# A change to a kernel

A Trainium2 kernel in raw Bass. Each change is traced through the code before it is run; then its result is given, and at the end why.

## The inputs

From the reference program:

~~~python
D_MODEL = 1024
BATCH = 1
SEQ = 256
DEPTH = 2
D_MLSTM = D_MODEL
N_MLSTM_HEADS = 4
MLSTM_HEAD_DIM = D_MLSTM // N_MLSTM_HEADS
D_CONV = D_MODEL
N_CONV_GROUPS = 8
D_MIX = D_MLSTM + D_CONV
D_IN_PROJ = 2 * D_MLSTM + 2 * D_CONV
MLSTM_CONV_K = 4
CONFORMER_CONV_K = 31
CHUNK = 128
D_FF = 4 * D_MODEL
N_ADA = 6
EPS = 1e-6
DEPTH_2 = 1
MEM_LEN = 256
RMS_EPS = 1e-6
NEG_INF = -1e30
FORCE = 1e6
POOL_WINDOWS = (2, 4, 8, 16)
POOL_GROUPS = len(POOL_WINDOWS)
POOL_GROUP_DIM = D_MODEL // 8
POOL_WIDTH = POOL_GROUPS * POOL_GROUP_DIM
NSA_HEADS = 16
NSA_KV_HEADS = 4
NSA_GROUP = NSA_HEADS // NSA_KV_HEADS
HEAD_DIM = 64
NSA_WIDTH = NSA_HEADS * HEAD_DIM
KV_WIDTH = NSA_KV_HEADS * HEAD_DIM
CMP_LEN = 32
CMP_STRIDE = 16
SEL_BLOCK = 64
N_SELECT = 16
WINDOW = 512
NSA_Q_BLOCK = 64
X_HEADS = 4
X_HEAD_DIM = 128
X_WIDTH = X_HEADS * X_HEAD_DIM
N_BUCKETS = 32
MAX_DISTANCE = 128
PEER_HEADS = 8
N_KEYS = 128
N_EXPERTS = N_KEYS * N_KEYS
PEER_QDIM = 256
PEER_HALF = PEER_QDIM // 2
def setup_inputs(seed=0):
    out = dict(first_inputs(seed))
    for name, value in second_inputs(seed + 1).items():
        if name != "x":
            out[name + "_2"] = value
    return out
def setup_inputs(seed=0):
    import zlib
    import numpy as np
    out = dict(_drawn_inputs(seed))
    spreads = {}
    factors = {'b_conv_m': 5.224,
     'g_mh': 3.716,
     'b_dw': 3.966,
     'g_cn': 2.967,
     'b_cn': 8.0,
     'pe_k_2': 64.0,
     'g_mem_2': 8.0,
     'g_ffn_2': 5.874,
     'rel_bias_2': 3.061,
     'pool_scale_2': 3.895}
    for name, (base, spread) in spreads.items():
        noise = np.random.default_rng([zlib.crc32(name.encode()), seed]).standard_normal(out[name].shape)
        drawn = base * np.exp(spread * noise) if base else spread * noise
        out[name] = __import__('jax').numpy.asarray(drawn.astype(out[name].dtype))
    for name, factor in factors.items():
        out[name] = (out[name] * factor).astype(out[name].dtype)
    return out
~~~

## The kernel

This version passes the check below. Parts that the changes do not touch are left out, as marked.

~~~python
from contextlib import ExitStack
import concourse.bass as bass
import numpy as np
from concourse import mybir
ALU = mybir.AluOpType
ACT = mybir.ActivationFunctionType
AX = mybir.AxisListType
F32 = mybir.dt.float32
U32 = mybir.dt.uint32
P = 128
T = 256
D = 1024
CT = D // P
DEPTH = 2
H = 4
DH = 256
# ... lines 17 to 20 left out
EPS = 1e-6
# ... lines 22 to 30 left out
B_CONV_M, G_MH, B_DW, G_CN, B_CN = 80, 88, 96, 104, 112
W_DW, W_CONV = 120, 368
NPC = 400
NH, G, R, HD = 16, 4, 4, 64
# ... lines 35 to 84 left out
def job_columns(a, name, l, j):
# ... lines 86 to 98 left out
    base = name.rstrip("0123456789")
    j = int(name[len(base):])
    if base in ("pool", "qx", "gm"):
        c = {"pool": 0, "qx": QX0, "gm": GM0}[base] + 256 * j
        return a["w_in_2"][0][:, c:c + 256]
    if base in ("memk", "memv"):
        c = 512 * (base == "memv") + 256 * j
        return a["w_mem_kv_2"][0][:, c:c + 256]
    if base in ("pool_out", "x_out"):
# ... lines 108 to 160 left out
def build_program(nc, a, out):
    ctx = ExitStack()
    with ctx:
        def sb(name, shape, dt=F32):
            return ctx.enter_context(nc.sbuf_tensor(name, shape, dt))
        ring = sb("ring", [P, RING, SLOT])
        xT = sb("xT", [P, CT, T])
        hT = sb("hT", [P, CT, T])
        tmp = sb("tmp", [P, CT, T])
# ... lines 170 to 175 left out
        U = cut(8192).rearrange("p (c t) -> p c t", t=T)
        xc = cut(2048).rearrange("p (c t) -> p c t", t=T)
        qT = cut(2048).rearrange("p (c t) -> p c t", t=T)
        kT = cut(2048).rearrange("p (c t) -> p c t", t=T)
        vtok = cut(2048).rearrange("p (s e) -> p s e", s=2)
# ... lines 181 to 207 left out
        bias = [piece(26624, 2048).rearrange("p (h t) -> p h t", h=NH), piece(28672, 4096).rearrange("p (h t) -> p h t", h=NH)]
# ... lines 209 to 229 left out
        small = sb("small", [P, 3584])
        def small_piece(lo, n, rows=P):
            return small[0:rows, lo:lo + n]
# ... lines 233 to 240 left out
        ident = sb("ident", [P, P])
        ones = sb("ones", [P, P])
        eps_col = sb("eps_col", [P, 1])
        causal = sb("causal", [P, 2, T])
        wpg = small_piece(1504, 512).rearrange("p (g d) -> p g d", g=4)
        pick = small_piece(2048, 512).rearrange("p (h q) -> p h q", h=H)
# ... lines 247 to 249 left out
        gates = small_piece(3328, 256)
        vwide = sb("vwide", [P, T])
        vrow = vwide[0:64, :]
        to_row = sb("to_row", [P, CT, CT])
        fold = to_row[:, CT - 1, :]
        grow = wqkv.rearrange("p m c e -> p (m c e)")[0:H, 0:7 * T].rearrange("p (n t) -> p n t", t=T)
        fgr = grow[:, 0:3, :]
        lrow = grow[:, 3:7, :]
# ... lines 258 to 269 stand in the diff
        bgate = small_piece(448, 96).rearrange("p (s n) -> p s n", s=2)
        has = sb("has", [P, 1])
        cmpv = small_piece(384, 2 * NCMP).rearrange("p (g c) -> p g c", g=2)
        cmpk = small_piece(2560, G * NCMP).rearrange("p (g c) -> p g c", g=G)
        cmp_rows = small_piece(3072, P, 64)
        vc = small_piece(544, 256, NCMP).rearrange("p (g e) -> p g e", g=2)
        pcmp = small_piece(800, 120).rearrange("p (b r c) -> p b r c", b=2, r=R)
        pcmpT = small_piece(920, 512, NCMP).rearrange("p (r t) -> p r t", r=R)
        stat = small_piece(1432, 72).rearrange("p (b n m r) -> p b n m r", b=2, n=3, m=3)
# ... lines 279 to 281 left out
        top_v = small_piece(0, 64).rearrange("p (c k) -> p c k", k=TOPK)
        top_i = small_piece(256, 64).bitcast(U32).rearrange("p (c k) -> p c k", k=TOPK)
        top_f = small_piece(512, 64).rearrange("p (c k) -> p c k", k=TOPK)
        best = small_piece(768, 32).rearrange("p (c k) -> p c k", k=TOPK)
        pos = small_piece(896, 32).bitcast(U32).rearrange("p (c k) -> p c k", k=TOPK)
        half = small_piece(1024, 64).bitcast(U32).rearrange("p (c k) -> p c k", c=2)
        half_f = small_piece(1280, 64).rearrange("p (c k) -> p c k", c=2)
        part = small_piece(1536, 64).rearrange("p (c k) -> p c k", c=2)
# ... lines 290 to 295 stand in the diff
        bias_dram = nc.dram_tensor("bias_dram", (P, NH, 512), F32, kind="Internal").ap()
        pj = [ctx.enter_context(nc.psum_tensor(f"pj{i}", [P, 2, T], F32)) for i in range(2)]
        st = ctx.enter_context(nc.psum_tensor("st", [P, CT, T], F32))
        ms = [ctx.enter_context(nc.psum_tensor(f"ms{i}", [P, 2, T], F32)) for i in range(2)]
        sems = {}
        def sem(name):
            if name not in sems:
                sems[name] = ctx.enter_context(nc.semaphore(name))
            return sems[name]
# ... lines 305 to 333 left out
        def _(sp):
# ... lines 335 to 349 left out
            def load_layer(l):
                if l:
                    sp.wait_ge(sem("head_done"), H * l)
# ... lines 353 to 358 left out
                sp.dma_start(wvT, a["wvT"][l].rearrange("p (c d) -> p c d", d=DH)).then_inc(sem("wg_in"), 16)
# ... lines 360 to 374 left out
        def _(pool):
            nc.gpsimd.memset(ident[:, :], 0.0).then_inc(sem("pool_c"), 1)
            nc.gpsimd.memset(causal[:, :, :], 0.0).then_inc(sem("pool_c"), 1)
            nc.gpsimd.memset(pick[:, :, :], 0.0).then_inc(sem("pool_c"), 1)
            nc.gpsimd.memset(to_row[:, :, :], 0.0)
            nc.gpsimd.memset(bg[:, :], 0.0)
# ... lines 381 to 386 stand in the diff
                                    pattern=[[-1, P]], channel_multiplier=1)
            nc.gpsimd.affine_select(out=causal[:, :, :], in_=causal[:, :, :], compare_op=ALU.is_ge, fill=NEG, base=0,
# ... lines 389 to 394 stand in the diff
                                        pattern=[[-1, 2 * H]], channel_multiplier=1).then_inc(sem("pool_c"), 1)
            for n in range(4):
                i = nc.gpsimd.affine_select(out=pick[:, :, :], in_=pick[:, :, :], compare_op=ALU.not_equal, fill=1.0, base=-32 * n,
                                            pattern=[[-1, H], [0, P]], channel_multiplier=1)
                if n < 3:
# ... lines 400 to 404 left out
            nc.gpsimd.affine_select(out=has[:, :], in_=has[:, :], compare_op=ALU.is_ge, fill=0.0, base=-(CMP_LEN - 1),
                                    pattern=[[0, 1]], channel_multiplier=1)
# ... lines 407 to 415 left out
            pool.wait_ge(sem("head_done"), H * DEPTH)
# ... lines 417 to 422 left out
            pool.dma_start(bias_dram.rearrange("p h u -> h p u"), bias_w[0:NH, :].unsqueeze(1).broadcast_to([NH, P, 512])).then_inc(sem("bias_out"), 16)
            pool.wait_ge(sem("bias_out"), 16)
            for s in range(2):
                n = P * (s + 1)
                src = bass.AP(tensor=bias_dram.tensor, offset=255 - P * s, ap=[[NH * 512 - 1, P], [512, NH], [1, n]])
                pool.dma_start(bias[s], src).then_inc(sem("toeplitz_in"), 16)
# ... lines 429 to 459 left out
        def _(pe):
            bank = 0
            emptied = {"proj_drained": 0, "merge_drained": 0}
            emptied_at = []
            def take_bank(by="proj_drained", other=False):
                nonlocal bank
                if bank >= 2 and not other:
                    pe.wait_ge(sem(emptied_at[bank - 2][0]), emptied_at[bank - 2][1])
# ... lines 468 to 475 left out
            def row_of(lo, r, k):
                return pick[lo:lo + k, r, :]
# ... lines 478 to 483 left out
            def spread_x():
# ... lines 485 to 487 left out
                nc.tensor.matmul(ms[1][:, 0, :], ones[:, :], x_diag, start=True, stop=True).then_inc(sem("x_spread"), 1)
            def keep_awake(b, n):
                for _ in range(n):
                    nc.tensor.matmul(b, ones[:, :], causal[:, 0, :], start=True, stop=True)
            def norm_pair(n, mem=None):
# ... lines 493 to 502 left out
                nc.tensor.matmul(ms[0][:, 0, :], ones[:, :], y_diag, start=True, stop=True).then_inc(sem("y_spread"), 1)
# ... lines 504 to 565 left out
            for l in range(DEPTH):
# ... lines 567 to 581 left out
                drained = bank
                pe.wait_ge(sem("wqkv_in"), 16 * (l + 1))
                def heads_of(m, src, ready=None):
                    for h in range(H):
# ... lines 586 to 592 left out
                        i.then_inc(sem("qkv_made"), 1)
                for hp in range(2):
                    for s in range(2):
                        if s == 0:
                            pe.wait_ge(sem("proj_drained"), drained - 2 * (1 - hp))
# ... lines 598 to 603 left out
                        i.then_inc(sem("qkv_made"), 1)
# ... lines 605 to 614 left out
                pe.wait_ge(sem("proj_drained"), bank)
# ... lines 616 to 627 left out
                if l:
                    take_bank(other=True)
                    wide_tile(("w_in", l, 4), 1, st[:, 0:2, :])
                    b = take_bank()
                    for n in range(2):
                        mem_half("memk1", n, b)
# ... lines 634 to 651 stand in the diff
                            i = nc.tensor.matmul(ms[1][:, s, t0:T], kT[:, 2 * h + d, P * s:P * s + P], qT[:, 2 * h + d, t0:T],
                                                 start=(d == 0), stop=(d == 1))
                    i.then_inc(sem("scores_made"), 1)
                    z = ("w_in", l, 5 + h)
                    if h < 3:
# ... lines 657 to 666 stand in the diff
                                                 start=(s == 0), stop=(s == 1))
# ... lines 668 to 696 stand in the diff
                pe.wait_ge(sem("var_inverse"), 2 * l + 1)
                for h in range(H):
                    q = 32 * (h % 2)
                    i = nc.tensor.matmul(st[:, 2 * (h % 2) + h // 2, :], row_of(q, h // 2, 32), vwide[q:q + 32, :], start=True, stop=True)
                i.then_inc(sem("hm_spread"), 1)
# ... lines 702 to 708 stand in the diff
                        if j == 0 and half:
                            pe.wait_ge(sem("mix_ready"), CT * l + k - 7)
                        elif j == 0 and k % 2 == 0:
                            pe.wait_ge(sem("mlstm_ready"), 4 * l + k // 2 + 1)
                        i = nc.tensor.matmul(b[:, 0, :], w[:, k, :], U[:, 8 + k, :], start=(k == 0), stop=(k == 15))
                    if half:
                        i.then_inc(sem("slot_used"), 1)
                begun = [take_bank(), take_bank()]
# ... lines 717 to 725 stand in the diff
                    q = c // 2
                    i = nc.tensor.matmul(ms[0][32 * q:32 * q + 32, 0, :], to_rows(c % 2), tmp[:, c, :], start=(c % 2 == 0), stop=(c % 2 == 1))
                i.then_inc(sem("var_made"), 1)
                take_bank(other=True)
                begun.append(ms[1])
                out_half(2, begun[2], 0)
                pe.wait_ge(sem("var_inverse"), 2 * l + 2)
                for c in range(CT):
                    at = 2 * (c % 4) + c // 4
                    q = 32 * (at // 2)
                    i = nc.tensor.matmul(st[:, at, :], row_of(q, at % 2, 32), vwide[q:q + 32, :], start=True, stop=True)
# ... lines 737 to 748 left out
                for j in range(16):
# ... lines 750 to 762 left out
                    if j == 1:
                        pe.wait_ge(sem("proj_drained"), hidden)
# ... lines 765 to 771 left out
            def columns(name, src, by="proj_drained", k_tiles=CT, tiles=(0, 1), last=True):
# ... lines 773 to 904 left out
            def fill(name):
# ... lines 906 to 1017 left out
        def _(act):
            steps = 0
            def link(i):
                nonlocal steps
                steps += 1
                i.then_inc(sem("act_step"), 1)
                act.wait_ge(sem("act_step"), steps)
            norms = 0
            bank = 0
            qkv = 0
            stds = 1
            def std_x():
# ... lines 1030 to 1032 left out
                nc.scalar.activation(x_inv, x_pos, ACT.Sqrt, bias=eps_col[:, 0:1], scale=1.0 / D).then_inc(sem("x_std"), 1)
            def norm_pair(n):
                act.wait_ge(sem("sums_kept"), n + 1)
                nc.scalar.activation(y_inv, y_sum, ACT.Sqrt, bias=eps_col[:, 0:1], scale=1.0 / D).then_inc(sem("y_std"), 1)
# ... lines 1037 to 1044 left out
            for c in range(CT):
                nc.scalar.activation(tmp[:, c, :], xT[:, c, :], ACT.Square).then_inc(sem("x_squared"), 1)
# ... lines 1047 to 1049 left out
            nc.scalar.activation(x_rstd, ms[1][:, 0, :], ACT.Sqrt, bias=eps_col[:, 0:1], scale=1.0 / D).then_inc(sem("x_std"), 1)
            act.wait_ge(sem("params_in"), 16)
            def drain(dst, func, n=2, job=None, other=None):
                nonlocal bank, qkv
                if job:
                    act.wait_ge(sem("slot_used"), job_at[job] + 1)
                else:
                    qkv += 1
                    act.wait_ge(sem("qkv_made"), qkv)
                i = nc.scalar.activation(dst, (other or pj[bank % 2])[:, 0:n, :], func)
                i.then_inc(sem("proj_drained"), 1)
                bank += 1
                return i
            h_tiles = 0
            def finish_h(l, shift):
                nonlocal h_tiles
                for c in range(CT):
                    h_tiles += 1
                    act.wait_ge(sem("h_scaled"), h_tiles)
                    nc.scalar.activation(hT[:, c, :], hT[:, c, :], ACT.Identity, bias=modc[:, l, shift + c:shift + c + 1]).then_inc(sem("h_ready"), 1)
            def drain_y(l, which, c, job, other=None):
# ... lines 1071 to 1074 left out
                nc.scalar.activation(y[:, c, :], src, ACT.Copy, scale=mod_scale[:, l, which, c:c + 1]).then_inc(sem("y_kept"), 1)
                if c > 1:
                    act.wait_ge(sem("y_summed"), CT * n + c)
                nc.scalar.activation(y_sq if c else y_acc, src, ACT.Square).then_inc(sem("proj_drained"), 1)
                bank += 1
                act.wait_ge(sem("y_kept"), CT * n + c + 1)
                nc.scalar.activation(yg_sq if c else yg_acc, y[:, c, :], ACT.Square).then_inc(sem("y_squared"), 1)
            def drain_u(l, js, other=None):
                for j in js:
                    drain(U[:, 2 * j:2 * j + 2, :], ACT.Sigmoid if j >= 12 or 4 <= j < 8 else ACT.Copy, job=("w_in", l, j), other=other)
            def keep_mem(dst, name):
                act.wait_ge(sem("slot_used"), job_at[(name, 2, 0)] + 1)
                return nc.scalar.copy(dst, st[:, 0:2, :])
            for l in range(DEPTH):
                finish_h(l, 0)
                if l == 0:
                    nc.scalar.activation(gsum[:, 0:1], eps_col[:, :], ACT.Sigmoid)
                if l:
                    keep_mem(kxT[:, 0:2, :], "memk0")
# ... lines 1094 to 1101 stand in the diff
                    if h == 1:
                        drain_u(l, W_IN_ORDER[11:12])
                        act.wait_ge(sem("wvg_made"), l + 1)
                        nc.scalar.copy(wvg, ms[0][:, 0, 0:64]).then_inc(sem("wvg_kept"), 1)
                    if h:
                        drain(qT[:, 2 * h - 2:2 * h, :], ACT.Copy)
                drain(qT[:, 6:8, :], ACT.Copy)
                for h in range(H):
                    drain(kT[:, 2 * h:2 * h + 2, :], ACT.Copy)
                act.wait_ge(sem("gates_made"), l + 1)
                nc.scalar.activation(gates[:, :], ms[0][:, 0, :], ACT.Identity, bias=bg[:, 0:1]).then_inc(sem("gates_kept"), 1)
                act.wait_ge(sem("qkv_made"), 12 * (l + 1))
                act.wait_ge(sem("fg_moved"), l + 1)
                link(nc.scalar.activation(fgr[:, 0, :], ms[0][0:H, 1, :], ACT.Copy))
                link(nc.scalar.activation(fgr[:, 1, :], fgr[:, 0, :], ACT.Abs))
# ... lines 1117 to 1145 stand in the diff
                    act.wait_ge(sem("gn_centred"), 4 * l + b + 1)
                    nc.scalar.activation(tmp[:, 2 * b:2 * b + 2, :], U[:, 16 + 2 * b:18 + 2 * b, :], ACT.Square).then_inc(sem("gn_squared"), 1)
                act.wait_ge(sem("var_made"), 2 * l + 2)
                nc.scalar.activation(vwide[:, :], ms[0][:, 0, :], ACT.Sqrt, bias=eps_col[:, 0:1], scale=1.0 / P).then_inc(sem("var_std"), 1)
                for c in range(CT):
                    if c % 2 == 0:
                        act.wait_ge(sem("gn_scaled"), 4 * l + c // 2 + 1)
                    nc.scalar.activation(U[:, 16 + c, :], U[:, 16 + c, :], ACT.Silu, bias=pc[:, l, B_CN + c:B_CN + c + 1],
                                         scale=pc[:, l, G_CN + c:G_CN + c + 1]).then_inc(sem("mix_ready"), 1)
# ... lines 1155 to 1162 left out
                for j in range(16):
# ... lines 1164 to 1166 left out
                    nc.scalar.activation(link_dst, link_dst, ACT.Square).then_inc(sem("proj_drained"), 1)
                    bank += 1
                act.wait_ge(sem("mod_kept"), 4 if l == 0 else 5)
                for c in range(CT):
                    drain_y(l, 3, c, ("w_ff2", l, 2 * c + 1))
                    if l == 0 and c == 3:
# ... lines 1173 to 1175 left out
                        nc.scalar.activation(mstat[:, 1, :], mstat[:, 0, :], ACT.Sqrt, bias=eps_col[:, 0:1], scale=1.0 / D).then_inc(sem("mem_std"), 1)
# ... lines 1177 to 1182 left out
                    if l == DEPTH - 1 and c == 1:
                        act.wait_ge(sem("mem_turned"), 2)
                        nc.scalar.copy(bias_w[0:NH, 0:T], ms[1][0:NH, 0, :]).then_inc(sem("bias_rows"), 1)
                norm_pair(2 * l + 1)
            def drain2(dst, name, func=ACT.Copy, shape=None):
# ... lines 1188 to 1193 left out
                return nc.scalar.activation(dst, src, func).then_inc(sem("proj_drained"), 1)
# ... lines 1195 to 1197 left out
            def keep_keys(m, name):
# ... lines 1199 to 1203 left out
                i.then_inc(sem("proj_drained"), 1)
# ... lines 1205 to 1208 left out
            act.wait_ge(sem("proj_drained"), bank)
# ... lines 1210 to 1226 left out
            nc.scalar.copy(cmpv[:, :, :].rearrange("p g c -> p (g c)"), ms[0][:, 0, 32:32 + 2 * NCMP]).then_inc(sem("cmp_kept"), 1)
            drain2(qxT[:, 0:2, :], "qx0")
            act.wait_ge(sem("bgate_made"), 1)
            nc.scalar.activation(bgate[:, :, :].rearrange("p s n -> p (s n)"), pj[bank_of()][:, 0, 0:96], ACT.Sigmoid).then_inc(sem("proj_drained"), 1)
# ... lines 1231 to 1233 left out
            nc.scalar.copy(vc[:, :, :].rearrange("p g e -> p (g e)"), ms[1][0:NCMP, 1, :]).then_inc(sem("cmp_kept"), 1)
            turned = 0
            def keep_fill(name):
# ... lines 1237 to 1240 left out
                elif name == "mix":
                    for m in range(2):
# ... lines 1243 to 1246 left out
                        i.then_inc(sem("proj_drained"), 1)
                        bank += 1
                    act.wait_ge(sem("proj_drained"), bank)
# ... lines 1250 to 1254 left out
                else:
                    j = int(name[4:])
                    drain2(poolT[:, 2 * j:2 * j + 2, :], name)
                    if j == 1:
                        act.wait_ge(sem("proj_drained"), bank)
# ... lines 1260 to 1276 left out
            for u, (g, s) in enumerate(UNITS):
# ... lines 1278 to 1280 left out
                if g != "x":
                    turned += 1
                    act.wait_ge(sem("turned"), turned)
                    nc.scalar.copy(pcmpT[0:nb, :, :].rearrange("p r t -> p (r t)"), spare[0:nb, :]).then_inc(sem("spare_kept"), 1)
                for m in range(1 if g == "x" else 2):
                    for j in range(2 if g == "x" else s + 1):
# ... lines 1287 to 1289 left out
                        if g == "x" and j == 0:
                            nc.scalar.copy(dst, spare).then_inc(sem("spare_kept"), 1)
                            continue
                        nc.scalar.copy(dst, pj[bank_of()][:, :, :].rearrange("p a t -> p (a t)")).then_inc(sem("proj_drained"), 1)
                        bank += 1
                act.wait_ge(sem("spare_kept"), u + 1)
                act.wait_ge(sem("proj_drained"), bank)
# ... lines 1297 to 1307 left out
                i.then_inc(sem("proj_drained"), 1)
                bank += 1
                act.wait_ge(sem("proj_drained"), bank)
# ... lines 1311 to 1314 left out
            def keep_query(j):
                nonlocal bank
                act.wait_ge(sem("slot_used"), job_at[(f"peer_q{j}", 2, 0)] + 1)
                nc.scalar.copy(qpT[:, 2 * j:2 * j + 2, :], pj[bank_of()][:, :, :]).then_inc(sem("qp_kept"), 1)
                act.wait_ge(sem("qp_kept"), j + 2)
                act.sem_inc(sem("proj_drained"), 1)
                bank += 1
            def keep_scores(j):
                act.wait_ge(sem("sub_scores"), j + 2)
                nc.scalar.copy(s_sb[:, j].rearrange("p c t -> p (c t)"), ms[j % 2][:, :, :].rearrange("p a t -> p (a t)")).then_inc(sem("sub_scores_kept"), 1)
# ... lines 1325 to 1332 left out
            def diagonals(g):
                first, size = GROUPS[g]
                act.wait_ge(sem("wgt_ready"), g + 1)
                for m in range(first, first + size):
# ... lines 1337 to 1339 left out
                    nc.scalar.activation(diag[:, m % NDIAG, :], ident[:, :], ACT.Copy, scale=wgt[:, u, k:k + 1]).then_inc(sem("diag_ready"), 1)
            for s in range(2):
                act.wait_ge(sem("acc_made"), s + 1)
                link(nc.scalar.activation(h_tok[:, s, :], acc[:, s, :], ACT.Square, accum_out=mstat[:, 0, s:s + 1]))
                nc.scalar.activation(mstat[:, 1, s:s + 1], mstat[:, 0, s:s + 1], ACT.Sqrt, bias=eps_col[:, 0:1], scale=1.0 / D).then_inc(sem("row_std"), 1)
                if s:
                    gate_exp(0)
                for hf in range(2):
                    act.wait_ge(sem("tok_turned"), 2 * s + hf + 1)
                    nc.scalar.copy(hT[:, 4 * hf:4 * hf + 4, P * s:P * s + P], pj[bank_of()][:, :, :].rearrange("p a t -> p (a t)").rearrange("p (c t) -> p c t", t=P)).then_inc(sem("hp_ready"), 1)
                    act.wait_ge(sem("hp_ready"), 2 * s + hf + 1)
                    act.sem_inc(sem("proj_drained"), 1)
# ... lines 1352 to 1359 left out
                act.sem_inc(sem("proj_drained"), 1)
                bank += 1
                act.wait_ge(sem("sub_scores"), s + 1)
                nc.scalar.copy(s_sb[:, 0, 2 * s:2 * s + 2, :], ms[0][:, s, :].rearrange("p (q t) -> p q t", q=2)).then_inc(sem("sub_scores_kept"), 1)
            def final_std(s):
                act.wait_ge(sem("v_used"), (2 * PH - 1 + s) * TOPK)
                link(nc.scalar.activation(h_tok[:, s, :], acc[:, s, :], ACT.Square, accum_out=mstat[:, 0, s:s + 1]))
                nc.scalar.activation(mstat[:, 1, s:s + 1], mstat[:, 0, s:s + 1], ACT.Sqrt, bias=eps_col[:, 0:1], scale=1.0 / D).then_inc(sem("row_std"), 1)
# ... lines 1368 to 1390 left out
            nc.scalar.activation(mstat[:, 1, 1:2], mstat[:, 0, 1:2], ACT.Sqrt, bias=mstat[:, 1, 0:1], scale=1.0 / D).then_inc(sem("row_std"), 1)
        @block.vector
        def _(dve):
# ... lines 1394 to 1400 left out
            def link(i):
                dve.wait_ge(sem("dve_step"), count(i))
# ... lines 1403 to 1445 left out
            def norm_pair(n, then):
# ... lines 1447 to 1461 left out
                for c in range(CT):
                    dve.wait_ge(sem("dve_step"), scaled[c])
                    nc.vector.tensor_tensor(xT[:, c, :], xT[:, c, :], y[:, c, :], ALU.add).then_inc(sem("x_ready"), 1)
# ... lines 1465 to 1481 left out
            def long_conv(l, pair, taps=range(KC)):
# ... lines 1483 to 1487 left out
                dve.wait_ge(sem("proj_drained"), 60 * l + (2 * pair + 2 if pair < 3 else 16))
# ... lines 1489 to 1491 left out
            def short_conv(l):
                dve.wait_ge(sem("proj_drained"), 60 * l + 10)
# ... lines 1494 to 1497 left out
            def ada_tile(w, at=None):
                nonlocal ada_at
                at = ada_at if at is None else at
                nc.vector.tensor_tensor_reduce(w, w, c_act, 1.0, 0.0, ALU.mult, ALU.add, mod_sum[:, at:at + 1]).then_inc(sem("ada_used"), 1)
# ... lines 1502 to 1506 left out
            def first_h(c):
# ... lines 1508 to 1510 left out
                nc.vector.scalar_tensor_tensor(hT[:, c, :], xT[:, c, :], mod_scale[:, 0, 0, c:c + 1], x_rstd, ALU.mult, ALU.mult).then_inc(sem("h_scaled"), 1)
            def ada_chunks(count_):
                first = (ada_at - ADA_FIRST) // 2
                for n in range(first, first + count_):
                    dve.wait_ge(sem(f"ada_full{n % ADA_BUFS}"), 16 * (n // ADA_BUFS + 1))
                    for m in range(2):
                        ada_tile(ada_in[:, n % ADA_BUFS, m, :])
# ... lines 1518 to 1549 left out
            for l in range(DEPTH):
# ... lines 1551 to 1556 left out
                link(nc.vector.scalar_tensor_tensor(lrow[:, 0, :], fgr[:, 0, :], 0.0, fgr[:, 2, :], ALU.min, ALU.subtract))
                link(nc.vector.tensor_tensor_scan(lrow[:, 3, :], lrow[:, 0, :], zrow[:, :], 0.0, ALU.add, ALU.add))
                link(nc.vector.tensor_tensor(lrow[:, 2, :], ms[0][0:H, 0, :], lrow[:, 3, :], ALU.subtract))
                link(nc.vector.tensor_tensor_scan(lrow[:, 0, :], lrow[:, 2, :], zrow[:, :], 0.0, ALU.max, ALU.add))
                nc.vector.tensor_scalar(m_rows, lrow[:, 0, :], -1.0, None, ALU.mult)
                nc.vector.tensor_tensor(lrow[:, 1, :], lrow[:, 3, :], lrow[:, 0, :], ALU.add).then_inc(sem("m_ready"), 1)
                if l == 0:
                    long_conv(l, 3, range(KC - 5, KC))
# ... lines 1565 to 1571 stand in the diff
                    dve.wait_ge(sem("w_ready"), hn + 1)
                    dve.wait_ge(sem("scores_made"), hn + 1)
                    for s in range(2):
# ... lines 1575 to 1593 stand in the diff
                def times_z(b):
                    dve.wait_ge(sem("dve_step"), scaled[b])
                    nc.vector.tensor_tensor(U[:, 8 + 2 * b:10 + 2 * b, :], tmp[:, 2 * b:2 * b + 2, :], U[:, 8 + 2 * b:10 + 2 * b, :],
                                            ALU.mult).then_inc(sem("mlstm_ready"), 1)
                scaled = []
                for b in range(4):
                    for c in (2 * b, 2 * b + 1):
                        i = nc.vector.scalar_tensor_tensor(tmp[:, c, :], tmp[:, c, :], col(l, G_MH, c), st[:, 2 * (b % 2) + b // 2, :], ALU.mult, ALU.mult)
# ... lines 1602 to 1605 left out
                for b in range(4):
                    dve.wait_ge(sem("gn_summed"), 4 * l + b + 1)
                    lo = (2 * b + 4) % CT
                    nc.vector.scalar_tensor_tensor(U[:, 16 + 2 * b:18 + 2 * b, :], st[:, lo:lo + 2, :], -1.0 / P, U[:, 16 + 2 * b:18 + 2 * b, :],
                                                   ALU.mult, ALU.add).then_inc(sem("gn_centred"), 1)
                dve.wait_ge(sem("var_std"), 2 * l + 2)
                nc.vector.reciprocal(vwide[:, :], vwide[:, :]).then_inc(sem("var_inverse"), 1)
                for b in range(4):
                    dve.wait_ge(sem("gn_spread"), 4 * l + b + 1)
                    nc.vector.tensor_tensor(U[:, 16 + 2 * b:18 + 2 * b, :], U[:, 16 + 2 * b:18 + 2 * b, :], st[:, 2 * b:2 * b + 2, :], ALU.mult).then_inc(sem("gn_scaled"), 1)
# ... lines 1616 to 1645 left out
            dve.wait_ge(sem("proj_drained"), GATE_BANK - 5)
            both_halves(k2T[0])
            dve.wait_ge(sem("proj_drained"), GATE_BANK - 3)
# ... lines 1649 to 1651 left out
            dve.wait_ge(sem("proj_drained"), GATE_BANK)
# ... lines 1653 to 1655 left out
            def merge(job, tiles, branch, how):
# ... lines 1657 to 1666 left out
                nc.vector.tensor_tensor(dst, dst, g, ALU.add).then_inc(sem("merge_drained"), 1)
# ... lines 1668 to 1693 left out
            def probabilities(u):
# ... lines 1695 to 1698 left out
                if g == "x":
                    link(nc.vector.reciprocal(sv[:, 2, 1, :], sv[:, 1, 1, :]))
                    nc.vector.tensor_tensor(pb[:, 0], pb[:, 0], sv[:, 2, 1, :].unsqueeze(2).broadcast_to([P, R, T]), ALU.mult).then_inc(sem("probs_ready"), 1)
# ... lines 1702 to 1744 left out
            for j in range(2):
                for k in range(2):
                    done = ("half_slot", 2 + j + 1, MERGE_BANKS[8 + 2 * j + k]) if k == 0 else ("slot_used", job_at[(f"x_out{j}", 2, 0)] + 1, MERGE_BANKS[8 + 2 * j + k])
# ... lines 1748 to 1766 left out
            def ids_of(u, at, n):
# ... lines 1768 to 1780 left out
                nc.vector.scalar_tensor_tensor(ids[:, TOPK * u + at:TOPK * u + at + n], part[:, 0, lo:hi], float(P), part[:, 1, lo:hi],
                                               ALU.mult, ALU.add).then_inc(sem("ids_ready"), 1)
# ... lines 1783 to 1861 left out
~~~

## The check

Each version is built for the chip and then run in the instruction-level simulator with its race detector on. The run must end, and the outputs must be finite and agree with the reference within bounds. A version can fail by a data race, a semaphore race, a deadlock, NaN or inf, wrong values, a read of memory that it has not written, or a refusal by the build. The simulator fills memory that was never written with NaN and refuses most reads of bytes that still belong to an earlier tile.

## Change 1, to the kernel above

~~~diff
--- before.py
+++ after.py
@@ -258,12 +258,14 @@
         ada_first = region[:, 0:16384].rearrange("p (j m d) -> p j m d", j=PAIRS, d=D)
         zrow = small_piece(3072, 256, H)
         m_rows = small_piece(1536, 256, H)
-        en_rows = small[32:32 + H, 1792:2048]
+        rows_at = small_piece(2560, 64, H)
+        en_rows = small_piece(1792, 256, 64)
+        den = small_piece(1280, 256, 64)
+        den_eps = small_piece(2624, 256, 64)
+        tiny_col = small_piece(2900, 1)
         rcol = sb("rcol", [P, 2, H])
         wlog = small_piece(0, 512).rearrange("p (s t) -> p s t", s=2)
         sT = small_piece(512, 512).rearrange("p (s t) -> p s t", s=2)
-        en_b = small_piece(1024, 256)
-        den = small_piece(1280, 256)
         pc2 = sb("pc2", [P, 20])
         pe_T = sb("pe_T", [P, 2, CMP_LEN])
         wgn = small_piece(0, 384).rearrange("p (k n) -> p k n", k=CT)
@@ -290,6 +292,7 @@
         ids = small_piece(1792, 256).bitcast(U32)
         gate = small_piece(2048, 256).rearrange("p (u k) -> p u k", k=TOPK)
         gsum = sb("gsum", [P, 2 * PH])
+        v_mean = gsum[:, 8:16]
         dots = small_piece(2304, 256).rearrange("p (u k) -> p u k", k=TOPK)
         wgt = small_piece(2560, 256).rearrange("p (u k) -> p u k", k=TOPK)
         iota16 = sb("iota16", [P, TOPK])
@@ -381,6 +384,8 @@
             nc.gpsimd.memset(ones[:, :], 1.0)
             nc.gpsimd.memset(vwide[:, :], 0.0)
             nc.gpsimd.memset(eps_col[:, :], EPS)
+            nc.gpsimd.memset(tiny_col[:, :], 1e-36)
+            nc.gpsimd.memset(rows_at[:, :], 0.0)
             nc.gpsimd.memset(zrow[:, :], 0.0).then_inc(sem("pool_c"), 1)
             pool.wait_ge(sem("pool_c"), 4)
             nc.gpsimd.affine_select(out=ident[:, :], in_=ident[:, :], compare_op=ALU.not_equal, fill=1.0, base=0,
@@ -389,6 +394,8 @@
                                     pattern=[[-P, 2], [1, T]], channel_multiplier=-1)
             nc.gpsimd.affine_select(out=to_row[:, 0:CT - 1, :], in_=to_row[:, 0:CT - 1, :], compare_op=ALU.not_equal, fill=1.0, base=0,
                                     pattern=[[1, CT - 1], [-1, CT]], channel_multiplier=0)
+            nc.gpsimd.affine_select(out=rows_at.rearrange("p (q c) -> p q c", q=2), in_=rows_at.rearrange("p (q c) -> p q c", q=2),
+                                    compare_op=ALU.not_equal, fill=1.0, base=0, pattern=[[-1, 2], [-2, 32]], channel_multiplier=1)
             for n, at in enumerate((0, 40, 80, 120)):
                 pool.wait_ge(sem("pool_c"), 4 + n)
                 nc.gpsimd.affine_select(out=fold[:, :], in_=fold[:, :], compare_op=ALU.not_equal, fill=1.0, base=-at,
@@ -634,18 +641,26 @@
                 else:
                     wide("w_in", l, [4])
                     keep_awake(st[:, 0, :], 6)
-                pe.wait_ge(sem("rows_ready"), l + 1)
+                pe.wait_ge(sem("m_ready"), l + 1)
                 for s in range(2):
                     i = nc.tensor.transpose(ms[0][:, 0, H * s:H * s + H], lrow[:, 2, P * s:P * s + P], ident[0:H, 0:H])
                 i.then_inc(sem("r_turned"), 1)
+                nc.tensor.matmul(st[0:64, 5, :], rows_at, lrow[:, 1, :], start=True, stop=True).then_inc(sem("r_turned"), 1)
+                def to_rows(r):
+                    return to_row[:, :, :].rearrange("p r c -> p (r c)")[:, CT * r:CT * r + 32]
+                def head_var(h):
+                    q, r = h % 2, h // 2
+                    pe.wait_ge(sem("hm_squared"), H * l + h + 1)
+                    for e in range(2):
+                        i = nc.tensor.matmul(st[32 * q:32 * q + 32, 2, :], to_rows(r), qT[:, 2 * h + e, :], start=(r == 0 and e == 0), stop=False)
+                    return i
                 for h in range(H):
                     hn = l * H + h
                     if h == 0:
                         pe.wait_ge(sem("rcol_kept"), l + 1)
                     else:
                         pe.wait_ge(sem("head_done"), hn)
-                    nc.tensor.matmul(ms[0][:, 0, :], row_of(0, h, H), m_rows, start=True, stop=True)
-                    nc.tensor.matmul(st[:, 2, :], row_of(32, h, H), en_rows, start=True, stop=True).then_inc(sem("rows_spread"), 1)
+                    nc.tensor.matmul(ms[0][:, 0, :], row_of(0, h, H), m_rows, start=True, stop=True).then_inc(sem("rows_spread"), 1)
                     for s in range(2):
                         t0 = P * s
                         for d in range(2):
@@ -657,10 +672,16 @@
                         b = take_bank()
                         wide_tile(z, 0, b)
                     else:
-                        keep_awake(st[:, 0, :], 3)
+                        for done in range(3):
+                            head_var(done)
                     pe.wait_ge(sem("s_ready"), hn + 1)
+                    q, r = h % 2, h // 2
                     for s in range(2):
-                        i = nc.tensor.matmul(st[:, 4, P * s:T], ones[:, :], sT[:, s, P * s:T], start=(s == 0), stop=(s == 1))
+                        i = nc.tensor.matmul(st[32 * q:32 * q + 32, 4, P * s:T], to_rows(r), sT[:, s, P * s:T], start=(r == 0 and s == 0), stop=(r == 1 and s == 1))
+                    if h == 3:
+                        i.then_inc(sem("den_made"), 1)
+                    if h:
+                        pe.wait_ge(sem("hm_squared"), hn)
                     for e in range(2):
                         for s in range(2):
                             i = nc.tensor.matmul(st[:, 6 + e, P * s:T], vtok[:, s, DH * h + P * e:DH * h + P * e + P], sT[:, s, P * s:T],
@@ -668,29 +689,20 @@
                     i.then_inc(sem("num_made"), 1)
                     if h < 3:
                         wide_tile(z, 1, b)
-                for h in range(H):
-                    if h == 3:
-                        keep_awake(ms[1][:, 0, :], 2)
-                    pe.wait_ge(sem("head_done"), l * H + h + 1)
-                    for e in range(2):
-                        i = nc.tensor.matmul(st[:, h, :], ones[:, :], tmp[:, 2 * h + e, :], start=(e == 0), stop=(e == 1))
-                    i.then_inc(sem("hm_summed"), 1)
-                def to_rows(r):
-                    return to_row[:, :, :].rearrange("p r c -> p (r c)")[:, CT * r:CT * r + 32]
-                for r in range(H // 2):
-                    for e in range(2):
-                        for q in range(2):
-                            h = 2 * r + q
-                            if e == 0:
-                                pe.wait_ge(sem("hm_squared"), H * l + h + 1)
-                            i = nc.tensor.matmul(ms[0][32 * q:32 * q + 32, 0, :], to_rows(r), hT[:, 2 * h + e, :],
-                                                 start=(r == 0 and e == 0), stop=(r == H // 2 - 1 and e == 1))
-                i.then_inc(sem("var_made"), 1)
-                pe.wait_ge(sem("conv_ready"), 4 * (l + 1))
-                for c in range(4):
-                    i = nc.tensor.matmul(st[:, 4 + c, :], ones[:, :], U[:, 16 + c, :], start=True, stop=True)
+                def group_sums(c):
+                    i = nc.tensor.matmul(st[:, (c + 4) % CT, :], ones[:, :], U[:, 16 + c, :], start=True, stop=True)
                     if c % 2:
                         i.then_inc(sem("gn_summed"), 1)
+                pe.wait_ge(sem("den_ready"), l + 1)
+                for q in (0, 32):
+                    nc.tensor.matmul(st[q:q + 32, 2, :], ident[0:64, q:q + 32], den_eps, start=False, stop=(q == 0))
+                pe.wait_ge(sem("conv_ready"), 4 * (l + 1))
+                group_sums(0)
+                group_sums(1)
+                head_var(3).then_inc(sem("var_made"), 1)
+                pe.wait_ge(sem("head_done"), H * (l + 1))
+                group_sums(2)
+                group_sums(3)
                 if l:
                     b = take_bank()
                     mem_half("memv0", 0, b)
@@ -702,7 +714,7 @@
                 if l:
                     mem_half("memv0", 1, b)
                 else:
-                    keep_awake(ms[1][:, 0, :], 4)
+                    keep_awake(ms[1][:, 0, :], 2)
                 def out_half(j, b, half):
                     w = ring_slot(("w_out", l, j)).rearrange("p (k n) -> p k n", n=P)
                     for k in range(8 * half, 8 * half + 8):
@@ -717,9 +729,7 @@
                 for j in range(2):
                     out_half(j, begun[j], 0)
                 for c in range(4, CT):
-                    i = nc.tensor.matmul(st[:, c - 4, :], ones[:, :], U[:, 16 + c, :], start=True, stop=True)
-                    if c % 2:
-                        i.then_inc(sem("gn_summed"), 1)
+                    group_sums(c)
                 for c in range(CT):
                     if c % 2 == 0:
                         pe.wait_ge(sem("gn_squared"), 4 * l + c // 2 + 1)
@@ -1094,8 +1104,18 @@
                 drain_u(l, W_IN_ORDER[:10])
                 for hp in range(2):
                     for s in range(2):
-                        drain(vtok[:, s, 512 * hp:512 * hp + 512].rearrange("p (a t) -> p a t", a=2), ACT.Copy)
+                        qkv += 1
+                        act.wait_ge(sem("qkv_made"), qkv)
+                        for h in (2 * hp, 2 * hp + 1):
+                            i = nc.scalar.activation(vtok[:, s, DH * h:DH * h + DH], pj[bank % 2][:, h % 2, :], ACT.Identity, accum_out=v_mean[:, H * s + h:H * s + h + 1])
+                        i.then_inc(sem("proj_drained"), 1)
+                        bank += 1
                 drain_u(l, W_IN_ORDER[10:11])
+                act.wait_ge(sem("proj_drained"), bank)
+                link(nc.scalar.activation(v_mean, v_mean, ACT.Copy, scale=-1.0 / DH))
+                for s in range(2):
+                    for h in range(H):
+                        nc.scalar.activation(vtok[:, s, DH * h:DH * h + DH], vtok[:, s, DH * h:DH * h + DH], ACT.Identity, bias=v_mean[:, H * s + h:H * s + h + 1])
                 for h in range(H):
                     act.wait_ge(sem("conv_m_ready"), H * l + h + 1)
                     nc.scalar.activation(xc[:, 2 * h:2 * h + 2, :], xc[:, 2 * h:2 * h + 2, :], ACT.Silu).then_inc(sem("xc_ready"), 1)
@@ -1117,29 +1137,24 @@
                 link(nc.scalar.activation(fgr[:, 1, :], fgr[:, 1, :], ACT.Exp, scale=-1.0))
                 nc.scalar.activation(fgr[:, 2, :], fgr[:, 1, :], ACT.Ln, bias=ones[0:H, 0:1]).then_inc(sem("softplus"), 1)
                 drain_u(l, [4], st[:, 0:2, :] if l else None)
-                act.wait_ge(sem("m_ready"), l + 1)
-                nc.scalar.activation(en_rows, lrow[:, 1, :], ACT.Exp, scale=-1.0).then_inc(sem("rows_ready"), 1)
                 if l:
                     drain(kxT[:, 2:4, :], ACT.Copy, job=("memk1", 2, 0))
-                act.wait_ge(sem("r_turned"), l + 1)
+                act.wait_ge(sem("r_turned"), 2 * l + 1)
                 nc.scalar.copy(rcol[:, :, :].rearrange("p s h -> p (s h)"), ms[0][:, 0, 0:2 * H]).then_inc(sem("rcol_kept"), 1)
+                act.wait_ge(sem("r_turned"), 2 * l + 2)
+                nc.scalar.activation(en_rows, st[0:64, 5, :], ACT.Exp, scale=-1.0)
                 for h in range(H):
                     hn = l * H + h
-                    act.wait_ge(sem("rows_spread"), hn + 1)
-                    if hn:
-                        act.wait_ge(sem("head_done"), hn)
-                    nc.scalar.copy(en_b[:, :], st[:, 2, :]).then_inc(sem("en_kept"), 1)
                     act.wait_ge(sem("wlog_ready"), hn + 1)
                     nc.scalar.activation(wlog[:, 0, :], wlog[:, 0, :], ACT.Exp)
                     nc.scalar.activation(wlog[:, 1, P:T], wlog[:, 1, P:T], ACT.Exp).then_inc(sem("w_ready"), 1)
+                    act.wait_ge(sem("num_made"), hn + 1)
+                    nc.scalar.activation(qT[:, 2 * h:2 * h + 2, :], st[:, 6:8, :], ACT.Square).then_inc(sem("hm_squared"), 1)
                     if h < 3:
                         drain_u(l, [5 + h])
                         nc.scalar.activation(gsum[:, 0:1], eps_col[:, :], ACT.Exp)
-                for h in range(H):
-                    act.wait_ge(sem("hm_centred"), H * l + h + 1)
-                    nc.scalar.activation(hT[:, 2 * h:2 * h + 2, :], tmp[:, 2 * h:2 * h + 2, :], ACT.Square).then_inc(sem("hm_squared"), 1)
                 act.wait_ge(sem("var_made"), 2 * l + 1)
-                nc.scalar.activation(vrow, ms[0][0:64, 0, :], ACT.Sqrt, bias=eps_col[0:64, 0:1], scale=1.0 / DH).then_inc(sem("var_std"), 1)
+                nc.scalar.activation(vrow, st[0:64, 2, :], ACT.Sqrt, bias=tiny_col[0:64, 0:1], scale=1.0 / DH).then_inc(sem("var_std"), 1)
                 if l:
                     drain(vx[:, :, 0:256], ACT.Copy, job=("memv0", 2, 0))
                 for b in range(4):
@@ -1565,7 +1580,7 @@
                 dve.wait_ge(sem("rcol_kept"), l + 1)
                 for h in range(H):
                     hn = l * H + h
-                    dve.wait_ge(sem("en_kept"), hn + 1)
+                    dve.wait_ge(sem("rows_spread"), hn + 1)
                     for s in range(2):
                         i = nc.vector.scalar_tensor_tensor(wlog[:, s, P * s:T], ms[0][:, 0, P * s:T], rcol[:, s, h:h + 1], causal[:, s, P * s:T], ALU.add, ALU.add)
                     i.then_inc(sem("wlog_ready"), 1)
@@ -1575,19 +1590,16 @@
                         i = nc.vector.scalar_tensor_tensor(sT[:, s, P * s:T], ms[1][:, s, P * s:T], DH ** -0.5, wlog[:, s, P * s:T], ALU.mult, ALU.mult)
                     i.then_inc(sem("s_ready"), 1)
                     if l == 0:
-                        ada_chunks(1)
+                        ada_chunks((2, 1, 1, 0)[h])
+                    if h == 3:
+                        dve.wait_ge(sem("den_made"), l + 1)
+                        link(nc.vector.scalar_tensor_tensor(den, st[0:64, 4, :], -1.0, en_rows, ALU.mult, ALU.max))
+                        link(nc.vector.tensor_tensor(den, den, st[0:64, 4, :], ALU.max))
+                        nc.vector.scalar_tensor_tensor(den_eps, den, DH * EPS, den, ALU.mult, ALU.mult).then_inc(sem("den_ready"), 1)
                     dve.wait_ge(sem("num_made"), hn + 1)
-                    link(nc.vector.scalar_tensor_tensor(den[:, :], st[:, 4, :], -1.0, en_b[:, :], ALU.mult, ALU.max))
-                    link(nc.vector.tensor_tensor(den[:, :], den[:, :], st[:, 4, :], ALU.max))
-                    link(nc.vector.reciprocal(den[:, :], den[:, :]))
-                    nc.vector.tensor_tensor(tmp[:, 2 * h:2 * h + 2, :], st[:, 6:8, :], den[:, :].unsqueeze(1).broadcast_to([P, 2, T]), ALU.mult).then_inc(sem("head_done"), 1)
+                    nc.vector.tensor_copy(tmp[:, 2 * h:2 * h + 2, :], st[:, 6:8, :]).then_inc(sem("head_done"), 1)
                 if l == 0:
                     modulation(0, 16, 24, (2,))
-                for h in range(H):
-                    dve.wait_ge(sem("hm_summed"), H * l + (2 if h < 2 else 4))
-                    for e in range(2):
-                        i = nc.vector.scalar_tensor_tensor(tmp[:, 2 * h + e, :], st[:, h, :], -1.0 / DH, tmp[:, 2 * h + e, :], ALU.mult, ALU.add)
-                    i.then_inc(sem("hm_centred"), 1)
                 dve.wait_ge(sem("var_std"), 2 * l + 1)
                 nc.vector.reciprocal(vrow, vrow).then_inc(sem("var_inverse"), 1)
                 dve.wait_ge(sem("hm_spread"), l + 1)
~~~

### Trace

1. The diff, hunk by hunk.
- Buffers: `rows_at` 2560..2624 (4 rows), `en_rows` 1792..2048 (64 rows), `den` 1280..1536 (64 rows), `den_eps` 2624..2880, `tiny_col` 2900. `en_b` goes. `v_mean` is `gsum[:, 8:16]`.
- Pool: two memsets and one `affine_select` on `rows_at`.
- PE: waits `m_ready`, adds a matmul into `st[0:64, 5]`, row sums into `st[.., 4]` and `st[.., 2]`, and drops the mean matmuls. `group_sums` is reordered.
- ACT: vtok drains with sums, vtok centring, `en_rows` from `st`, squares into `qT`, Sqrt from `st[0:64, 2]` with `tiny_col`.
- DVE: waits `rows_spread`, ada counts 2, 1, 1, 0, one den chain at h = 3, a plain copy to `tmp`, no centring.

2. Pool constants. The memsets of `tiny_col` and `rows_at` stand before the zrow memset that brings `pool_c` to 4, and `pool.wait_ge(sem("pool_c"), 4)` precedes the select. The select fills where p - q - 2c = 0: q=0 gives (p0,c0), (p2,c1); q=1 gives (p1,c0), (p3,c1). Output row 32q+c therefore holds head q+2c, matching q = h%2, r = h//2. The select on `fold` and later increments follow it on the same queue.

3. Does `to_rows(r)` agree? The ones lie at flat 9r'. For r=0 the slice has ones at 0, 9, 18, 27; for r=1 at 1, 10, 19, 28. Row r gets the wanted head; the other rows get finite duplicates or zero. `row_of` picks only row 32n+r, so duplicates vanish if finite. On unused rows `en_rows` is exp(0)=1, so den is at least 1 and the root is finite.

4. Algebra. vtok minus its head mean makes the numerator centred, because each output is a sum over vtok rows. Old result: x/den, normalised with sqrt(var/den² + EPS). New: num / sqrt(sum/DH + EPS·den² + 1e-36). `den_eps` is DH·EPS·den², and scale 1/DH restores EPS·den². Equal. The scan gives m ≥ i_t, so exp(-m) is bounded by exp(-i_t); squaring it is no evident overflow.

5. vtok drain. hp=0: h = 0, 1, source `pj[bank % 2][:, h % 2, :]`, destination 256h. hp=1: h = 2, 3, halves 0, 1. One `proj_drained` per tile, `bank` up by one, as `drain` did. v_mean columns 4s+h are 0..7, inside gsum's 16. The read-back waits `act.wait_ge(sem("proj_drained"), bank)`, and the scaling is linked before its use as bias. The gate path uses `wvg`, apparently not vtok. PE reads vtok after `s_ready`, which follows `w_ready`, later on ACT's FIFO than the centring.

6. `st` tile 5 and tile 4 share a bank (four banks: 01, 23, 45, 67). PE writes 5 and increments `r_turned` to 2l+2; ACT reads it. Can PE write tile 4 during that read? At h=0 it waits `s_ready`, behind DVE's `w_ready`, behind ACT's wlog Exp, issued after the `en_rows` Exp on a strict FIFO. Ordered. At `2 * l + 1` the transposes are complete, since PE matmuls finish in order.

7. Accumulation bits in tile 4. h=0 starts quadrant 0, h=1 starts quadrant 1, h=2 and 3 add. No other start matmul touches that bank between. Numerators use tiles 6 and 7, keep-awake no longer runs there. `den_made` comes at h=3. DVE reads 4 with `en_rows` (one PSUM input), then `den_ready`; PE waits `den_ready` before `group_sums(0)` overwrites tile 4.

8. Accumulation bits in tile 2. `head_var(0)` starts quadrant 0, `head_var(1)` quadrant 1, `head_var(2)` adds. The den matmuls use start=False: `ident[0:64, q:q+32]` picks rows q..q+31, legal for K=64. `group_sums(0)` and `(1)` go to bank 45, so they clear nothing here. `head_var(3)` adds into quadrant 1. That quadrant never gets stop=True. The PSUM page of the Trainium skill says last_mm has no observable effect, so the values stand; whether a builder check minds is not printed.

9. Overwriting `qT` with squares. PE's scores of head h read `qT[:, 2h..]` before `num_made`, and ACT writes after it. PE reads squares only after `hm_squared` 4l+h+1. At h=3 it needs 4l+3 at most, from heads 0..2 whose numerators are already issued. No cycle: ACT's h=2 drain needs `wide_tile(z, 1, b)`, issued before h=3.

10. Tiles 6 and 7. Both `act` (Square) and `dve` (`tensor_copy`) wait `num_made` hn+1 and read `st[:, 6:8, :]`, all four quadrants, with nothing ordering them. The next writes are safe: PE waits `head_done` hn and `hm_squared` hn for h=1..3, and after the loop `head_var(3)` plus `head_done` 4(l+1) before `group_sums(2)`. But the PSUM page of the Trainium skill says ScalarE and VectorE reading one bank × quadrant at once raise a collision, reads included. Does the check's detector count two reads? No write takes part, so ordinary race rules do not catch it. This remains a real concern for the chip and an open one for the simulator.

11. DVE's `tmp` for head 3: copied, then multiplied in place. `var_made` comes before PE waits the last `head_done`, so `var_std` alone does not order it. However, `hm_spread` follows `pe.wait_ge(sem("head_done"), H * (l + 1))`, and DVE waits `hm_spread`. Closed there.

12. Removed semaphores: `rows_ready`, `en_kept`, `hm_summed`, `hm_centred`. Their printed waits all go too. `var_made` still rises twice per layer. `gn_summed` rises at c = 1, 3, 5, 7, with tiles 4..7 then 0..3, matching DVE's lo. Ada chunks total 4 as before. At h=0, `rows_spread` 4l+1 comes after the row matmul into ms[0]; the next head rewrites it after `head_done`.

13. Lifetimes past `head_done`. PE now reads `den_eps` and qT, and ACT reads `tiny_col`, after `head_done` can reach 8. Pool wakes on that count and writes, in printed code, `bias` at 26624 and up in another range. `cmpk` (2560 and up) is used only in the second block. SP's layer load waits 4 and fills weights; `lrow[:, 1]` was read by PE long before. Lines 417 to 422 and 353 to 358 are left out and cannot be judged. Columns 2560..2901 meet no other first-phase piece that is printed.

14. Weighing. Values, bits, counts and waits close. The riskiest new access is the reuse of bank 67, closed by `pe.wait_ge(sem("hm_squared"), hn)` and `head_done`. What remains is the unordered ACT/DVE double read of `st[:, 6:8]`, the open stop flag, and hidden users of `small`. The forecast is a pass, with a bank conflict report as the nearest rival.

Verdict before the run: it passes the check (chance of passing: 69 in 100).

### Result

The version failed with a data race.

~~~text
PsumBankConflict: PSUM bank conflict (core 0): Activation READ(st) and the earlier DVE READ(st) both use PSUM bank 5, partitions 0-31, and nothing orders them: the earlier instruction is DVE instruction #361 and engine Activation is only synchronized with DVE instructions through #352.
Prior Instruction I-9436 : DVE TensorCopy wait:S[num_made]>=1 out=[dt.float32@tmp_set:[[2048, 128], [1, 512]]] in=[dt.float32@st_set+1536:[[2048, 128], [1, 512]]]  update:S[head_done]++1
Current Instruction I-6791 : ACT Activation wait:S[num_made]>=1 out=[dt.float32@region_set+10240:[[32768, 128], [1, 512]]] in=[dt.float32@st_set+1536:[[2048, 128], [1, 512]], 0, 1, 0] func=ActivationFunctionType.Square  update:S[hm_squared]++1
~~~

## Trying a fix

Step 10 already found this fault. The message's two readers of `st` bank 5 are DVE's `tensor_copy` and ACT's Square over `st[:, 6:8, :]`, both released by `num_made` >= 1. DVE should wait for `hm_squared`, so that `head_done` covers both reads.

~~~diff
--- before.py
+++ after.py
@@ -1598,4 +1598,5 @@
                         nc.vector.scalar_tensor_tensor(den_eps, den, DH * EPS, den, ALU.mult, ALU.mult).then_inc(sem("den_ready"), 1)
                     dve.wait_ge(sem("num_made"), hn + 1)
+                    dve.wait_ge(sem("hm_squared"), hn + 1)
                     nc.vector.tensor_copy(tmp[:, 2 * h:2 * h + 2, :], st[:, 6:8, :]).then_inc(sem("head_done"), 1)
                 if l == 0:
~~~

The copy of each head now follows ACT's Square of that head. No cycle appears: ACT needs `wlog_ready`, `num_made` and the previous head's drain, all available before the DVE wait. PE's waits keep later writes behind both readers. Remaining risks are the accumulation in `st[32:64, 2, :]` that never gets stop=True, and users of `small` or of the new buffers in left-out lines. A pass is more likely than not. Chance of passing: 73 in 100.

The patched version stopped with an error in the simulator.

~~~text
RuntimeError: Attempt to read from psum tensor st but that data is in the middle of an accumulation group. 
~~~

### A second try, on top of the first

The first fault is gone: the run passes beyond the two bank 5 reads and stops on another one that it hid. The message names `st` and an open accumulation group, but neither engine nor tile. In `st[32:64, 2, :]` the group starts in `head_var(1)`; the den matmul for q = 32 has `stop=(q == 0)`, so False, and `head_var(3)`, the last writer, passes stop=False. ACT then takes the root of `st[0:64, 2, :]`, half of which is still open. Quadrant 0 closes in its den matmul, and both quadrants of tile 4 close at s == 1 of h = 2 and h = 3. The diff's `stop=False` in `head_var` set this off. Its second matmul for h = 3 must close the group; the den matmul cannot, because `head_var(3)` follows it.

~~~diff
--- before.py
+++ after.py
@@ -653,5 +653,5 @@
                     pe.wait_ge(sem("hm_squared"), H * l + h + 1)
                     for e in range(2):
-                        i = nc.tensor.matmul(st[32 * q:32 * q + 32, 2, :], to_rows(r), qT[:, 2 * h + e, :], start=(r == 0 and e == 0), stop=False)
+                        i = nc.tensor.matmul(st[32 * q:32 * q + 32, 2, :], to_rows(r), qT[:, 2 * h + e, :], start=(r == 0 and e == 0), stop=(h == 3 and e == 1))
                     return i
                 for h in range(H):
~~~

Each quadrant of tile 2 now ends with a matmul that has stop=True before `var_made` frees ACT's root, and the flag changes no sum, count or wait. Tile 4's closing matmul writes columns P:T only, but the numerators of the passing kernel close in the same way and were read whole. What remains is a race with left-out users of `small` or a value outside its bound. A pass is likely. Chance of passing: 80 in 100.

The patched version passed the check.

The run confirms that the one added wait and the closing flag satisfy the check together; the patched version was not run on a chip. The wait cures the double read and gives up only the overlap of Square and copy, which the bank rule forbids. The stop flag cures the open group that the simulator refused. By the PSUM page's account of `last_mm` it changes no chip value, so the second patch only satisfies the simulator; the wait is the part that removes a fault of the chip. The change's aims are kept, and the check asks for no further mend.

## Why change 1 failed

The rule is the one that step 10 took from the Trainium skill's PSUM page: two engines may not use one bank and quadrant at once, reads against reads included. Before the change, in the head loop, DVE alone read `st[:, 6:8, :]`. ACT's printed read of `st` in the head loop was `st[:, 2, :]`, in another bank, so no order between the two readers was needed. The move of the squares to ACT's reading of `st` took that separation away.

A chip would be exposed too (not run): that page measures `PSUM_COLLISION`, status 1004 and mostly wrong data for colliding ScalarE and VectorE reads.

The second fault has a rule of its own, which the run showed: the simulator refuses a read of PSUM data whose accumulation group is still open. An open group therefore has to be closed by a stop flag before another engine reads it. The old variance chain had one in `stop=(r == H // 2 - 1 and e == 1)`. On a chip, by the same page, the flag has no observable effect, and a synchronised read in mid-group is allowed.

The trace in hindsight. Step 10 found the exact pair and then discounted it, leaving the simulator's answer open: "No write takes part, so ordinary race rules do not catch it." That assumed a detector blind to read pairs. The step had just cited the skill's rule that includes reads, and the check runs with its race detector on. Two waits on the same `num_made` value, on two engines, with no semaphore between the Square and the copy, were enough to forecast a failure by a PSUM bank conflict, which step 14 named only as the nearest rival to a pass.

Step 14 then wrote that the waits close, and ranked this bank's reuse as the riskiest new access. The reuse is indeed closed by `pe.wait_ge(sem("hm_squared"), hn)` and `head_done`, which protect the next PE write. The waits as a whole did not close, since none ordered one reader against the other.

Step 8 saw the second fault as well: "That quadrant never gets stop=True." It rightly judged the chip's values unharmed and left the tool's answer open. The first try's run gave that answer with an error, and the patched version passes with the flag set. The removed lines closed their group explicitly, which was a reason to give the missing flag, listed as open in step 14, more weight in the forecast.

To carry over. When a change makes another engine read or write a PSUM bank, at the same bytes or at others, check that the two engines' accesses are ordered against each other wherever they share a quadrant of that bank. A shared wait on the producer, and waits before the next write, do not do that. When a change reorders the matmuls of a group, check too that the last one in each quadrant carries the stop flag before the data is read, because the simulator requires it.
